# Two-layer transformer with three attention kinds, gated merge and routed experts

A Trainium2 kernel in raw Bass, and a series of changes to it. Each change is traced through the code, then its result is given.

The kernel runs two layers over 256 context and 512 latent positions, streaming weights through a six-slot ring that the sync engine fills as `slot_done` rises. In `heads`, each block of 128 queries passes through 12 units made of 16 maps: the tensor engine computes `scores`, `transposes` and `values`, the vector engine `maxima`, `mix` and `outputs`, and the scalar engine `exps` and `evacuate`. Counting semaphores with opening credits, such as 2 on `exp_done`, 1 on `pt_ev` and 2 on `o_ev`, bound how far each engine may run ahead of the readers of `PS`, `probs`, `probs_t` and `tiny`. `merge_block` then gates three branches into `y_fm`, and an expert loop of four turns with two pairs each selects tokens, runs the experts and combines their results into `x_fm`. In that loop `dc_ev` counts the groups of four copies into `y_ctx`, and `cb_ev` and `cbc_ev` count the combined results taken out of PSUM.

## The inputs

The reference program's inputs, by name, type and shape:

~~~text
x: float32 [1, 512, 1024]
c: float32 [1, 1024]
ctx: float32 [1, 256, 1024]
c_ctx: float32 [1024]
w_mod: float32 [2, 1024, 6144]
b_mod: float32 [2, 6144]
norm1_g: float32 [2, 1024]
w_in: float32 [2, 1024, 5888]
na_rpb: float32 [2, 4, 15, 31]
diff_lambda: float32 [2, 4, 64]
diff_subln_g: float32 [2, 128]
swa_sink: float32 [2, 4]
w_branch_na: float32 [2, 256, 1024]
w_branch_diff: float32 [2, 512, 1024]
w_branch_swa: float32 [2, 256, 1024]
w_out: float32 [2, 1024, 1024]
norm2_g: float32 [2, 1024]
w_router: float32 [2, 1024, 16]
w_expert_gate: float32 [2, 16, 1024, 1024]
w_expert_up: float32 [2, 16, 1024, 1024]
w_expert_down: float32 [2, 16, 1024, 1024]
final_g: float32 [1024]
~~~

## The kernel

This version passes the check below. Parts that the changes do not touch are left out, as marked.

~~~python
import math
from contextlib import ExitStack
import numpy as np
import concourse.bass as bass
from concourse import mybir
D = 1024
KD = D // 128
NC_, NL = 256, 512
NT = NC_ + NL
DEPTH = 2
GRID_W = 64
NE = 16
CAP_L, CAP_C = 2 * NL // NE, 2 * NC_ // NE
SLOT = 2048
RING = 6
NEG = -1.0e30
SCALE = 64 ** -0.5
EPS = 1e-6
FF_HALF = 512
MOD_SLOTS, QK_SLOTS, V_SLOTS, MERGE_SLOTS, OUT_SLOTS, MOE_SLOTS = 24, 8, 4, 16, 4, 12 * NE
QK0 = MOD_SLOTS
V0 = QK0 + QK_SLOTS
# ... lines 23 to 25 left out
LAYER_SLOTS = MOE0 + MOE_SLOTS
TOTAL_SLOTS = DEPTH * LAYER_SLOTS
O_BMOD, O_G1, O_G2, O_SUBG, O_LAM, O_SINK, O_WR = 0, 48, 56, 64, 192, 448, 452
SMALL = O_WR + 128
O_C, O_FG, O_ID, O_IOTA = 0, 16, 24, 152
GLOBAL = O_IOTA + 64
N_Q, N_K = 8, 7
ROPE_BLOCKS = (2, 3, 4, 5, 6, 7, 10, 11, 12, 13, 14)
N_UNITS, N_MAPS = 12, 16
def unit_list():
    units = []
    for h in range(4):
        units.append(("na", h // 2, 8 + h // 2, 64 * h, 64 * h, h, None))
    for h in range(4):
        units.append(("diff", 2 + h, 10 + h, 256 + 128 * h, 256 + 128 * h, None, None))
    for j in range(2):
        for kv in range(2):
            head = 2 * kv + j
            units.append(("swa", 6 + j, 14, 768 + 64 * kv, 768 + 64 * head, 4, head))
    return units
def build(nc, stream, x_in, small_in, global_in, rope_in, mask_in, rpb_in, out):
    f32 = mybir.dt.float32
    ALU = mybir.AluOpType
    ACT = mybir.ActivationFunctionType
    AX = mybir.AxisListType.X
    UNITS = unit_list()
    MAPS = [(u, half) for u in range(N_UNITS) for half in ((0, 1) if UNITS[u][0] == "diff" else (None,))]
    FIRST_MAP = [min(n for n, (v, _) in enumerate(MAPS) if v == u) for u in range(N_UNITS)]
    LAST_MAP = [max(n for n, (v, _) in enumerate(MAPS) if v == u) for u in range(N_UNITS)]
    ctx = ExitStack()
    with ctx:
        def sb(name, shape):
            return ctx.enter_context(nc.sbuf_tensor(name, shape, f32))
        def sem(name):
            return ctx.enter_context(nc.semaphore(name))
        def sems(name):
            return [sem(f"{name}{L}") for L in range(DEPTH)]
# ... lines 63 to 77 left out
        ARENA = 27030
# ... lines 79 to 83 left out
        def carve(at, *dims):
            n = int(np.prod(dims))
            assert at + n <= ARENA, (at, n)
            flat = arena[:, at:at + n]
            if len(dims) == 2:
                flat = flat.rearrange("p (a b) -> p a b", a=dims[0])
            return flat, at + n
# ... lines 91 to 134 left out
        PS = [ctx.enter_context(nc.psum_tensor(f"PS{i}", [128, 1024], f32)) for i in range(4)]
        rpb_scr = [nc.dram_tensor(f"rpb_scr{L}", (60, 64, 128), f32, kind="Internal").ap() for L in range(DEPTH)]
        x_scr = nc.dram_tensor("x_scr", (128, KD, NT), f32, kind="Internal").ap()
# ... lines 138 to 144 left out
        NORMS = 2 * DEPTH + 1
# ... lines 146 to 176 left out
            def __init__(self, engine, s):
                self.engine, self.s, self.count, self.extra = engine, s, 0, 0
            def done(self, ins):
                self.count += 1
                ins.then_inc(self.s, 1)
                self.engine.wait_ge(self.s, self.count + self.extra)
            def enter(self, i, step):
                self.start, self.step, self.extra = self.count, step, i * step
            def leave(self, trips):
                assert self.count - self.start == self.step, (self.count - self.start, self.step)
                self.count, self.extra = self.start + self.step * trips, 0
        def finished(L, slots):
            return RING + L * LAYER_SLOTS + slots
        def pieces(last):
            return [(NC_, NT, 0)] if last else [(0, 512, 0), (512, NT, 512)]
        def segments(last):
            return [(0, NC_, NT, 0)] if last else [(1, 0, NC_, 0), (0, NC_, NT, NC_)]
        def x_final(engine, L):
            engine.wait_ge(cb_ev, 4 + (L + 1) * KD * NE // 2)
            if L < DEPTH - 1:
                engine.wait_ge(cbc_ev, 2 + (L + 1) * 4 * NE // 4)
        block = ctx.enter_context(nc.Block())
        @block.sync
        def _(sp):
            rows = stream.rearrange("s p n -> p s n")
            def load(t, s, rotation):
                sp.wait_ge(slot_done, rotation * RING + s + 1)
                sp.dma_start(ring[:, s:s + 1, :], rows[:, bass.ds(t, 1), :]).then_inc(slot_loaded[s], 16)
            with sp.Fori(0, TOTAL_SLOTS // RING) as i:
                for s in range(RING):
# ... lines 207 to 213 left out
        def _(pool):
            pool.dma_start(x_fm, x_in).then_inc(x_in_s, 16)
            pool.dma_start(glob[:, :], global_in).then_inc(consts_in, 16)
            for L in range(DEPTH):
                last = L == DEPTH - 1
                if L:
                    x_final(pool, L - 1)
                    pool.dma_start(x_scr, x_fm).then_inc(x_saved, 16)
                pool.dma_start(small[:, :], small_in[L]).then_inc(small_in_s[L], 16)
                pool.memset(rpb_pad, 0.0).then_inc(pad_zeroed, 1)
                pool.wait_ge(pad_zeroed, L + 1)
                pool.dma_start(rpb_pad[:, 48:79], rpb_in[L]).then_inc(rpb_in_s[L], 16)
                pool.wait_ge(rpb_in_s[L], 16)
                pool.dma_start(rpb_scr[L], rpb_pad.unsqueeze(1).broadcast_to((60, 64, 128))).then_inc(rpb_out[L], 16)
                pool.dma_start(bias[:, 4, :], mask_in[:, 0:896]).then_inc(bias_in[L], 16)
                pool.dma_start(col_mask, mask_in[:, 896:896 + GRID_W]).then_inc(bias_in[L], 16)
                pool.dma_start(rope, rope_in).then_inc(rope_in_s[L], 16)
                pool.wait_ge(rpb_out[L], 16)
                for h in range(4):
                    for half in range(2):
                        first = (15 * h + 1 - half) * 64 * 128 + GRID_W - 1
                        shifted = bass.AP(rpb_scr[L].tensor, first, [[127, 64], [64 * 128, 14], [1, 64]])
                        dst = bias[64 * half:64 * half + 64, h, :].rearrange("p (r c) -> p r c", c=64)
                        pool.dma_start(dst, shifted).then_inc(bias_in[L], 16)
                def stage_queries(key, first, trips):
                    with pool.Fori(0, trips) as turn:
                        b = turn + BLOCKS_BEFORE[key]
                        for n, (u, _) in enumerate(MAPS):
                            half = 64 * (n % 2)
                            pool.wait_ge(s_mm, b * N_MAPS + n + 1)
                            pool.tensor_copy(q_pad[half:half + 64, n % 2, :],
                                             qk[half:half + 64, UNITS[u][1], bass.ds(turn * 128 + first, 128)]
                                             ).then_inc(q_staged, 1)
                pool.wait_ge(qk_ev[L], N_Q + N_K)
                pool.wait_ge(rope_done[L], len(ROPE_BLOCKS))
                if not last:
                    stage_queries((L, "c"), 0, NC_ // 128)
                stage_queries((L, "l"), NC_, NL // 128)
                pool.wait_ge(y_done[L], KD + 1)
                if L:
                    pool.wait_ge(x_saved, 16)
                pool.dma_start(x_fm, x_scr if L else x_in).then_inc(x_back[L], 16)
        @block.tensor
        def _(pe):
            def take(L, t, rotations=0):
                n = L * LAYER_SLOTS + t
                pe.wait_ge(slot_loaded[n % RING], (rotations + n // RING + 1) * 16)
                return ring[:, n % RING, :]
            def norm_sums(n, last):
                for k in range(KD):
                    pe.wait_ge(sq_done, n * KD + k + 1)
                    for lo, hi, c in pieces(last):
                        m = pe.matmul(PS[2][:, c:c + hi - lo], ones[:, :], sq[:, k % 2, lo:hi],
                                      start=(k == 0), stop=(k == KD - 1))
                    m.then_inc(sum_done, 1)
            def product(tile, weights, moving, last, kn=KD, start=True):
                for k in range(kn):
                    for lo, hi, c in pieces(last):
                        m = pe.matmul(PS[tile][:, c:c + hi - lo], weights[:, 128 * k:128 * k + 128],
                                      moving[:, k, lo:hi], start=(k == 0), stop=(k == kn - 1))
                return m
            def heads(key, trips, n_keys):
                with pe.Fori(0, trips) as turn:
                    b = turn + BLOCKS_BEFORE[key]
                    def scores(n):
                        pe.wait_ge(q_staged, b * N_MAPS + n + 1)
                        pe.wait_ge(exp_done, b * N_MAPS + n + 1)
                        for lo in range(0, n_keys, 512):
                            hi = min(lo + 512, n_keys)
                            m = pe.matmul(PS[n % 2][:, lo:hi], q_pad[:, n % 2, :], qk[:, UNITS[MAPS[n][0]][2], lo:hi],
                                          start=True, stop=True)
                        m.then_inc(s_mm, 1)
                    def transposes(u):
                        if UNITS[u][0] == "diff":
                            pe.wait_ge(mix_done, b * 4 + u - 4 + 1)
                        else:
                            pe.wait_ge(exp_done, b * N_MAPS + FIRST_MAP[u] + 3)
                        pe.wait_ge(pt_ev, b * N_UNITS + u + 1)
                        if u == 0:
                            pe.wait_ge(ot_ev, b + 1)
                        for kb in range(n_keys // 128):
                            m = pe.transpose(PS[2][:, 128 * kb:128 * kb + 128],
                                             probs[:, FIRST_MAP[u] % 4, 128 * kb:128 * kb + 128], ident)
                        m.then_inc(pt_mm, 1)
                    def values(u):
                        kind, qb, kb_, vc, oc, br, sk = UNITS[u]
                        w = 128 if kind == "diff" else 64
                        pe.wait_ge(pt_ev, b * N_UNITS + u + 2)
                        pe.wait_ge(o_ev, b * N_UNITS + u + 1)
                        for kb in range(n_keys // 128):
                            m = pe.matmul(PS[3][:, 512 * (u % 2):512 * (u % 2) + w],
                                          probs_t[:, u % 2, 128 * kb:128 * kb + 128], v_tok[:, kb, vc:vc + w],
                                          start=(kb == 0), stop=(kb == n_keys // 128 - 1))
                        m.then_inc(o_mm, 1)
                    scores(0)
                    for n in range(N_MAPS + 3):
                        if n + 1 < N_MAPS:
                            scores(n + 1)
                        if n - 2 in LAST_MAP:
                            transposes(LAST_MAP.index(n - 2))
                        if n - 3 in LAST_MAP:
                            values(LAST_MAP.index(n - 3))
                    pe.wait_ge(o_norm, b + 1)
                    for k in range(KD):
                        m = pe.transpose(PS[2][:, 128 * k:128 * k + 128], o_tok[:, 128 * k:128 * k + 128], ident)
                    m.then_inc(ot_mm, 1)
                pe.wait_ge(ot_ev, BLOCKS_BEFORE[key] + trips + 1)
            def merge_block(L, j, t, rotations):
                last = L == DEPTH - 1
                wa = take(L, t, rotations)
                pe.wait_ge(br_ev[L], 3 * j + 1)
                product(0, wa[:, 0:1024], h_fm, last).then_inc(gate_mm[L], 1)
                pe.wait_ge(br_ev[L], 3 * j + 2)
                product(1, wa[:, 1024:2048], h_fm, last).then_inc(slot_done, 1)
                wb = take(L, t + 1, rotations)
                pe.wait_ge(br_ev[L], 3 * j + 3)
                product(2, wb[:, 0:1024], h_fm, last).then_inc(gate_mm[L], 1)
                for br, (k0, kn) in enumerate(((0, 2), (2, 4), (6, 2))):
                    pe.wait_ge(gate_ev[L], 3 * j + br + 1)
                    m = product(br, wb[:, 1024 + 128 * k0:2048], o_fm[:, k0:KD, :], last, kn)
                    m.then_inc(slot_done if br == 2 else br_mm[L], 1)
            def expert_up(L, turn, t, tile, lhs, lhs_c, ctx_too):
                passes = (0, 1) if ctx_too else (0,)
                for p in passes:
                    for s in range(4):
                        w = take(L, t + s, 8 * turn) if p == 0 else ring[:, (L * LAYER_SLOTS + t + s) % RING, :]
                        for kk in range(2):
                            k = 2 * s + kk
                            row = w[:, 1024 * kk:1024 * kk + 1024]
                            n_t, width, src, at = ((2, 512, lhs, 0), (4, 256, lhs_c, 512))[p]
                            for g in range(n_t):
                                m = pe.matmul(PS[tile][128 // n_t * g:128 // n_t * (g + 1), at:at + width],
                                              src(k), row[:, width * g:width * (g + 1)],
                                              start=(k == 0), stop=(k == KD - 1))
                        if p == passes[-1]:
                            m.then_inc(slot_done, 1)
            pe.sem_inc(slot_done, RING)
            pe.sem_inc(s_mm, 2)
            pe.sem_inc(pt_mm, N_UNITS)
            pe.sem_inc(o_mm, 2)
            pe.sem_inc(ot_mm, 1)
# ... lines 355 to 357 left out
            for L in range(DEPTH):
# ... lines 359 to 402 left out
                pe.wait_ge(rope_done[L], len(ROPE_BLOCKS))
                if ctx_too:
                    heads((L, "c"), NC_ // 128, NC_)
                heads((L, "l"), NL // 128, NT)
                with pe.Fori(0, 2) as i:
                    for j in range(3):
                        merge_block(L, 3 * i + j, MERGE0 + 2 * j, i)
                for j in (6, 7):
                    merge_block(L, j, MERGE0 + 2 * j, 0)
                pe.wait_ge(y_done[L], KD + 1)
                for s in range(OUT_SLOTS):
                    if s >= 2:
                        pe.wait_ge(out_ev[L], 2 * s - 2)
                    w = take(L, OUT0 + s)
                    for j in (2 * s, 2 * s + 1):
                        m = product(j % 4, w[:, 1024 * (j % 2):1024 * (j % 2) + 1024], y_fm, last)
# ... lines 419 to 450 left out
                with pe.Fori(0, NE // 4) as turn:
                    i = turn + L * (NE // 4)
                    for pair in range(2):
                        pr = i * 2 + pair
                        pe.wait_ge(cb_ev, pr * KD + 4)
                        pe.wait_ge(sel_done, pr + 1)
                        for k in range(KD):
                            for nb in range(4):
# ... lines 459 to 473 left out
                        m.then_inc(st_mm, 1)
                        pe.wait_ge(gat_ev, pr + 1)
                        if ctx_too and pair == 0:
                            pe.wait_ge(gatc_ev, i + 1)
                        t = MOE0 + 24 * pair
                        for par in range(2):
                            q = 2 * pair + par
                            e = i * 4 + q
                            def lhs(k):
                                return xs[:, k, 64 * par:64 * par + 64]
                            def lhs_c(k):
                                return xsc[:, k, 32 * q:32 * q + 32]
# ... lines 486 to 490 left out
                            else:
                                pe.wait_ge(st_ev, pr + 1)
                            expert_up(L, turn, t + 8 * par + 4, 1, lhs, lhs_c, ctx_too)
                        for par in range(2):
# ... lines 495 to 505 left out
                            def lhs(k):
                                at = 128 * (k % 4) + 64 * (k // 4)
                                return hid_t[:, q % 2, at:at + 64]
                            def lhs_c(k):
                                at = 512 + 128 * (k % 2) + 32 * (k // 2)
                                return hid_t[:, q % 2, at:at + 32]
                            expert_up(L, turn, t + 16 + 4 * par, 0 if par else 2, lhs, lhs_c, ctx_too)
                        pe.wait_ge(d_ev, pr * 2 + 2)
                        if ctx_too:
                            pe.wait_ge(dc_ev, pr * 2 + 2)
                        for k in range(KD):
                            pe.wait_ge(cb_ev, pr * KD + k + 1)
                            bank = PS[1 + (k % 4) // 2][:, 512 * (k % 2):512 * (k % 2) + 512]
                            pe.matmul(bank, y_pair[:, 128 * k:128 * k + 128], selw_t, start=True, stop=True
                                      ).then_inc(cb_mm, 1)
                        if ctx_too and pair == 1:
                            for c in range(4):
                                pe.wait_ge(cbc_ev, i * 4 + c + 1)
                                for k in (2 * c, 2 * c + 1):
                                    at = 512 * (c % 2) + 256 * (k % 2)
                                    m = pe.matmul(PS[3][:, at:at + 256], y_ctx[:, 128 * k:128 * k + 128], selcw_t,
                                                  start=True, stop=True)
                                m.then_inc(cbc_mm, 1)
# ... lines 529 to 531 left out
        def _(act):
# ... lines 533 to 553 left out
            def modulation(L):
                for r in range(3):
                    act.wait_ge(slot_done, finished(L, KD * (r + 1)))
                    if r:
                        act.wait_ge(mod_tr[L], r)
                    act.activation(mod_row, PS[0][:, 0:512], ACT.Copy).then_inc(mod_ev[L], 1)
            def heads(key, first, trips, n_keys):
                L = key[0]
                latent = key[1] == "l"
                with act.Fori(0, trips) as turn:
                    b = turn + BLOCKS_BEFORE[key]
                    chain.enter(turn, 4)
                    def exps(n):
                        kind, qb, kb, vc, oc, br, sk = UNITS[MAPS[n][0]]
                        t8 = 8 * (n % 8)
                        nm = tiny[:, t8 + 3:t8 + 4]
                        act.wait_ge(max_done, b * N_MAPS + n + 1)
                        if kind == "diff" or not latent:
                            before = MAPS[(n - 4) % N_MAPS][0] + 1 + (N_UNITS if n >= 4 else 0)
                            act.wait_ge(pt_mm, b * N_UNITS + before)
                            if sk is not None:
                                act.activation(tiny[:, t8 + 6:t8 + 7], sink8[:, sk:sk + 1], ACT.Exp, bias=nm, scale=SCALE)
                            act.activation(probs[:, n % 4, 0:n_keys], PS[n % 2][:, 0:n_keys], ACT.Exp, bias=nm,
                                           scale=SCALE, accum_out=tiny[:, t8 + 4:t8 + 5]).then_inc(exp_done, 1)
                        else:
                            if sk is not None:
                                act.activation(tiny[:, t8 + 6:t8 + 7], sink8[:, sk:sk + 1], ACT.Exp, bias=nm, scale=SCALE)
                            act.activation(probs[:, n % 4, NC_:NT], probs[:, n % 4, NC_:NT], ACT.Exp, bias=nm,
                                           scale=SCALE, accum_out=tiny[:, t8 + 4:t8 + 5])
                            act.activation(probs[:, n % 4, 0:NC_], PS[n % 2][:, 0:NC_], ACT.Exp, bias=nm,
                                           scale=SCALE, accum_out=tiny[:, t8 + 5:t8 + 6]).then_inc(exp_done, 1)
                    def evacuate(u):
                        act.wait_ge(pt_mm, b * N_UNITS + u + 1 + N_UNITS)
                        act.wait_ge(o_mm, b * N_UNITS + u + 1)
                        act.activation(probs_t[:, u % 2, 0:n_keys], PS[2][:, 0:n_keys], ACT.Copy).then_inc(pt_ev, 1)
                    for n in range(N_MAPS + 2):
                        if n < N_MAPS:
                            exps(n)
                        if n - 2 in LAST_MAP:
                            evacuate(LAST_MAP.index(n - 2))
                    act.wait_ge(o_ev, b * N_UNITS + 8 + 2)
                    for h in range(4):
                        chain.done(act.activation(junk[:, :], o_tok[:, 256 + 128 * h:384 + 128 * h], ACT.Square,
                                                  accum_out=ssq[:, h:h + 1]))
                    act.activation(rms4, ssq, ACT.Sqrt, bias=eps_col, scale=1.0 / 128).then_inc(sub_rms, 1)
                    act.wait_ge(ot_mm, b + 2)
                    act.activation(o_fm[:, :, bass.ds(turn * 128 + first, 128)],
                                   PS[2][:, :].rearrange("p (k t) -> p k t", k=KD), ACT.Copy).then_inc(ot_ev, 1)
                chain.leave(trips)
            def merge_block(L, j, done):
                lo = NC_ if L == DEPTH - 1 else 0
                for br in range(3):
                    if br == 1:
                        act.wait_ge(slot_done, done)
                    else:
                        act.wait_ge(gate_mm[L], 2 * j + 1 + br // 2)
                    act.activation(gate[:, br, lo:NT], PS[br][:, 0:NT - lo], ACT.Sigmoid).then_inc(gate_ev[L], 1)
            act.sem_inc(exp_done, 2)
            act.sem_inc(pt_ev, 1)
# ... lines 613 to 615 left out
            for L in range(DEPTH):
# ... lines 617 to 622 left out
                def x_ready_1():
                    if L:
                        x_final(act, L - 1)
                    else:
                        act.wait_ge(x_in_s, 16)
                norm(2 * L, False, x_ready_1, lambda k, v: amp[:, 0, k, v:v + 1], lambda k, v: mod[:, k, v:v + 1], h_fm)
                act.wait_ge(lam_in[L], 1)
                act.activation(tiny[:, 66:68], tiny[:, 66:68], ACT.Exp).then_inc(lam_exp[L], 1)
                act.wait_ge(rpb_out[L], 16)
                for j in range(N_Q + N_K):
# ... lines 633 to 645 left out
                def x_ready_2():
                    act.wait_ge(out_ev[L], KD)
# ... lines 648 to 652 left out
                act.wait_ge(ex_in[L], 1)
                act.activation(ex_t[:, nb0:6, :], ex_t[:, nb0:6, :], ACT.Exp).then_inc(ex_out[L], 1)
                for n, nb in enumerate(range(nb0, 6)):
                    act.wait_ge(ht_mm[L], n + 1)
                    act.activation(h_tok[:, nb, :], PS[n % 2][:, :], ACT.Copy).then_inc(ht_ev[L], 1)
                wide = NT if ctx_too else NL
                with act.Fori(0, NE // 4) as turn:
                    i = turn + L * (NE // 4)
                    for pair in range(2):
                        pr = i * 2 + pair
                        act.wait_ge(gat_mm, pr + 1)
                        act.activation(xs.rearrange("p k s -> p (k s)"), PS[2][:, :], ACT.Copy).then_inc(gat_ev, 1)
                        if ctx_too and pair == 0:
# ... lines 666 to 671 left out
                        for par in range(2):
                            act.wait_ge(hidt_mm, pr * 2 + par + 1)
                            act.activation(hid_t[:, par, 0:wide], PS[3][:, 0:wide], ACT.Copy).then_inc(hidt_ev, 1)
                            act.wait_ge(slot_done, turn * 48 + base + 16 + 4 * par + 4)
# ... lines 676 to 679 left out
            def x_ready_f():
                x_final(act, DEPTH - 1)
            norm(NORMS - 1, True, x_ready_f, lambda k, v: glob[:, O_FG + k:O_FG + k + 1], lambda k, v: zero_col, h_fm)
        @block.vector
        def _(dve):
            chain = Chain(dve, dve_chain)
            done = chain.done
            def norm(n, last, x_ready):
                lo = NC_ if last else 0
                x_ready()
                dve.wait_ge(rms_done, n + 1)
                if n % 2 == 0 and n < NORMS - 1:
                    modulation(n // 2)
                done(dve.reciprocal(rstd[:, lo:NT], rstd[:, lo:NT]))
                for k in range(KD):
                    if k >= 2:
                        dve.wait_ge(h_done, n * KD + k - 1)
                    dve.tensor_tensor(xr[:, k % 2, lo:NT], x_fm[:, k, lo:NT], rstd[:, lo:NT], ALU.mult
                                      ).then_inc(xr_done, 1)
# ... lines 699 to 715 left out
            def lambdas(L):
                init = 0.8 - 0.6 * math.exp(-0.3 * L)
                for n, dst in enumerate((lam_a, lam_b)):
                    a = small[:, O_LAM + 128 * n:O_LAM + 128 * n + 64]
                    b = small[:, O_LAM + 128 * n + 64:O_LAM + 128 * n + 128]
                    done(dve.tensor_tensor(lam_t, a, b, ALU.mult))
                    done(dve.tensor_reduce(dst, lam_t, AX, ALU.add))
                dve.tensor_scalar(sink8, small[:, O_SINK:O_SINK + 4], 1.0 / SCALE, None, ALU.mult)
                g = small[:, O_SUBG:O_SUBG + 128]
                dve.tensor_scalar(g, g, 1.0 - init, None, ALU.mult).then_inc(lam_in[L], 1)
                dve.wait_ge(lam_exp[L], 1)
                dve.tensor_scalar(neg_lam, lam_b, lam_a, -init, ALU.subtract, ALU.add).then_inc(bias_done[L], 1)
            def heads(key, trips, n_keys):
                L = key[0]
                latent = key[1] == "l"
                steps = 0
                for kind, *_ in UNITS:
                    steps += {"na": 4 if latent else 2, "diff": 5, "swa": 5 if latent else 4}[kind]
                with dve.Fori(0, trips) as turn:
                    b = turn + BLOCKS_BEFORE[key]
                    chain.enter(turn, steps + 1)
                    def maxima(n):
                        kind, qb, kb, vc, oc, br, sk = UNITS[MAPS[n][0]]
                        t8 = 8 * (n % 8)
                        mx0, mx1, nm = (tiny[:, t8 + c:t8 + c + 1] for c in (0, 1, 3))
                        dve.wait_ge(s_mm, b * N_MAPS + n + 3)
                        if kind == "diff" or not latent:
                            done(dve.tensor_reduce(mx0, PS[n % 2][:, 0:n_keys], AX, ALU.max))
                        else:
                            before = MAPS[(n - 4) % N_MAPS][0] + 1 + (N_UNITS if n >= 4 else 0)
                            dve.wait_ge(pt_mm, b * N_UNITS + before)
                            shifted = bias[:, br, bass.ds(384 - turn * 128, NL)]
                            done(dve.tensor_tensor(probs[:, n % 4, NC_:NT], PS[n % 2][:, NC_:NT], shifted, ALU.add))
                            dve.tensor_reduce(mx1, PS[n % 2][:, 0:NC_], AX, ALU.max)
                            done(dve.tensor_reduce(mx0, probs[:, n % 4, NC_:NT], AX, ALU.max))
                        both = mx1 if (kind != "diff" and latent) else mx0
                        if sk is not None:
                            done(dve.tensor_scalar(mx0, mx0, both, sink8[:, sk:sk + 1], ALU.max, ALU.max))
                            dve.tensor_scalar(nm, mx0, -SCALE, None, ALU.mult).then_inc(max_done, 1)
                        else:
                            dve.tensor_scalar(nm, mx0, both, -SCALE, ALU.max, ALU.mult).then_inc(max_done, 1)
                    def mix(u):
                        n = FIRST_MAP[u]
                        dve.wait_ge(exp_done, b * N_MAPS + n + 4)
                        s0 = tiny[:, 8 * (n % 8) + 4:8 * (n % 8) + 5]
                        s1 = tiny[:, 8 * ((n + 1) % 8) + 4:8 * ((n + 1) % 8) + 5]
                        r1 = tiny[:, 8 * ((n + 1) % 8) + 5:8 * ((n + 1) % 8) + 6]
                        coef = tiny[:, 8 * ((n + 1) % 8) + 6:8 * ((n + 1) % 8) + 7]
                        done(dve.reciprocal(r1, s1))
                        done(dve.tensor_scalar(coef, r1, s0, neg_lam, ALU.mult, ALU.mult))
                        dve.scalar_tensor_tensor(out=probs[:, n % 4, 0:n_keys], in0=probs[:, (n + 1) % 4, 0:n_keys],
                                                 scalar=coef, in1=probs[:, n % 4, 0:n_keys], op0=ALU.mult, op1=ALU.add
                                                 ).then_inc(mix_done, 1)
                    def outputs(u):
                        kind, qb, kb, vc, oc, br, sk = UNITS[u]
                        w = 128 if kind == "diff" else 64
                        t8 = 8 * (FIRST_MAP[u] % 8)
                        s0, s1, s2, rs = (tiny[:, t8 + c:t8 + c + 1] for c in (4, 5, 6, 7))
                        dve.wait_ge(o_mm, b * N_UNITS + u + 3)
                        if u == 0:
                            dve.wait_ge(ot_mm, b + 1)
                        if kind == "diff":
                            done(dve.reciprocal(rs, s0))
                        else:
                            if latent and sk is not None:
                                done(dve.tensor_scalar(s0, s0, s1, s2, ALU.add, ALU.add))
                            elif latent:
                                done(dve.tensor_scalar(s0, s0, s1, None, ALU.add))
                            elif sk is not None:
                                done(dve.tensor_scalar(s0, s0, s2, None, ALU.add))
                            done(dve.reciprocal(rs, s0))
                        dve.tensor_scalar(o_tok[:, oc:oc + w], PS[3][:, 512 * (u % 2):512 * (u % 2) + w], rs, None, ALU.mult
                                          ).then_inc(o_ev, 1)
                    for n in range(N_MAPS + 4):
                        if n < N_MAPS:
                            maxima(n)
                        if n - 1 in LAST_MAP and UNITS[LAST_MAP.index(n - 1)][0] == "diff":
                            mix(LAST_MAP.index(n - 1))
                        if n - 4 in LAST_MAP:
                            outputs(LAST_MAP.index(n - 4))
                    dve.wait_ge(sub_rms, b + 1)
                    done(dve.reciprocal(rr4, rms4))
                    dve.wait_ge(o_ev, b * N_UNITS + N_UNITS + 2)
                    for h in range(4):
                        o = o_tok[:, 256 + 128 * h:384 + 128 * h]
                        ins = dve.scalar_tensor_tensor(out=o, in0=o, scalar=rr4[:, h:h + 1],
                                                       in1=small[:, O_SUBG:O_SUBG + 128], op0=ALU.mult, op1=ALU.mult)
                    ins.then_inc(o_norm, 1)
                    if chain.count - chain.start != chain.step:
                        raise AssertionError((key, chain.count - chain.start, chain.step))
                chain.leave(trips)
            def merge_block(L, j, finish):
                lo = NC_ if L == DEPTH - 1 else 0
                dve.wait_ge(y_done[L], j + 1)
                for br in range(3):
                    if br == 2:
                        dve.wait_ge(slot_done, finish)
                    else:
                        dve.wait_ge(br_mm[L], 2 * j + 1 + br)
                    dve.tensor_tensor(term[:, br, lo:NT], gate[:, br, lo:NT], PS[br][:, 0:NT - lo], ALU.mult
                                      ).then_inc(br_ev[L], 1)
                dve.wait_ge(br_ev[L], 3 * j + 6)
                done(dve.tensor_tensor(term[:, 0, lo:NT], term[:, 0, lo:NT], term[:, 1, lo:NT], ALU.add))
                dst = y_fm[:, bass.ds(j, 1), lo:NT]
                dve.tensor_tensor(dst, term[:, 0:1, lo:NT], term[:, 2:3, lo:NT], ALU.add).then_inc(y_done[L], 1)
            dve.sem_inc(o_ev, 2)
            dve.sem_inc(cb_ev, 4)
            dve.sem_inc(cbc_ev, 2)
# ... lines 824 to 828 left out
            for L in range(DEPTH):
# ... lines 830 to 836 left out
                def x_ready_1():
                    if L == 0:
                        dve.wait_ge(x_in_s, 16)
# ... lines 840 to 842 left out
                for n, j in enumerate(ROPE_BLOCKS):
# ... lines 844 to 849 left out
                    done(dve.tensor_tensor(rot, rot, rope[:, 1, :], ALU.mult))
                    dve.tensor_tensor(v, v, rot, ALU.add).then_inc(rope_done[L], 1)
                for nb in range(NT // 128):
                    if nb < NT // 128 - 1:
# ... lines 854 to 858 left out
                dve.wait_ge(bias_in[L], 16 * 10)
                table = bias[:, 0:4, :].rearrange("p h (r c) -> p (h r) c", c=GRID_W)
                done(dve.scalar_tensor_tensor(out=table, in0=table, scalar=1.0 / SCALE,
                                              in1=col_mask.unsqueeze(1).broadcast_to((128, 56, GRID_W)),
                                              op0=ALU.mult, op1=ALU.add))
                if ctx_too:
                    heads((L, "c"), NC_ // 128, NC_)
                heads((L, "l"), NL // 128, NT)
                dve.sem_inc(br_ev[L], 3)
                dve.sem_inc(y_done[L], 1)
                with dve.Fori(0, 2) as i:
                    chain.enter(i, 3)
                    for j in range(3):
                        merge_block(L, 3 * i + j, finished(L, MERGE0 + 2 * j + 2) + i * 6)
                chain.leave(2)
                for j in (6, 7):
# ... lines 875 to 917 left out
                with dve.Fori(0, NE // 4) as turn:
                    i = turn + L * (NE // 4)
                    chain.enter(turn, 3 if ctx_too else 2)
                    for pair in range(2):
                        pr = i * 2 + pair
                        dve.wait_ge(st_mm, pr + 1)
                        if ctx_too and pair == 0:
                            four = selc.rearrange("p n (e s) -> p n e s", s=CAP_C)
# ... lines 926 to 936 left out
                        dve.tensor_tensor(selw.rearrange("p n (e s) -> p n e s", s=CAP_L), two, aff2, ALU.mult
                                          ).then_inc(sel_done, 1)
                        dve.wait_ge(st_mm, pr + 2)
                        if ctx_too and pair == 0:
                            dve.tensor_copy(selcw_t, PS[1][:, 512:768])
                        dve.tensor_copy(selw_t, PS[1][:, 0:512]).then_inc(st_ev, 1)
                        base = finished(L, MOE0 + 24 * pair)
                        for par in range(2):
                            dve.wait_ge(g_ev, pr * 2 + par + 1)
                            dve.wait_ge(slot_done, turn * 48 + base + 8 * par + 8)
                            dve.tensor_tensor(hid[:, par, 0:wide], silu[:, par, 0:wide], PS[1][:, 0:wide], ALU.mult
                                              ).then_inc(hid_done, 1)
                        if ctx_too:
                            for par in range(2):
                                q = 2 * pair + par
                                dve.wait_ge(slot_done, turn * 48 + base + 16 + 4 * par + 4)
                                for g in range(4):
                                    ins = dve.tensor_copy(y_ctx[32 * q:32 * q + 32, 256 * g:256 * g + 256],
                                                          PS[0 if par else 2][32 * g:32 * g + 32, 512:768])
                                ins.then_inc(dc_ev, 1)
                        for k in range(KD):
                            dve.wait_ge(cb_mm, pr * KD + k + 1)
                            bank = PS[1 + (k % 4) // 2][:, 512 * (k % 2):512 * (k % 2) + 512]
                            dve.scalar_tensor_tensor(out=x_fm[:, k, NC_:NT], in0=bank, scalar=mod[:, 40 + k, 0:1],
# ... lines 961 to 974 left out
def shape_tables():
# ... lines 976 to 981 left out
    rope = np.stack([np.tile(np.cos(ang), (2, 1)), np.tile(np.sin(ang) * sign, (2, 1))], axis=1).astype(f)
# ... lines 983 to 988 left out
def feature_blocks(w):
    k = w.shape[0] // 128
    return w.reshape(k, 128, -1, 128).transpose(2, 1, 0, 3).reshape(-1, 128, k * 128)
# ... lines 992 to 1016 left out
def columns(v):
    return v.reshape(-1, 128).T
def kernel(**inputs):
# ... lines 1020 to 1027 left out
    def rep(v):
        return np.broadcast_to(v.reshape(1, -1), (128, v.size))
# ... lines 1030 to 1040 left out
    args = [nc.dram_tensor(k, v.shape, mybir.dt.from_np(v.dtype), kind="ExternalInput").ap()
            for k, v in arrays.items()]
    out = nc.dram_tensor("out_fm", (128, KD, NL), mybir.dt.float32, kind="ExternalOutput").ap()
# ... lines 1044 to 1048 left out
~~~

## The check

Each version is built for the chip and then run in the instruction-level simulator with its race detector on. The run must end, and the outputs must be finite and agree with the reference within bounds. A version can fail by a data race (a PSUM bank conflict among them), a semaphore race, a deadlock, NaN or inf, wrong values, a read of memory that it has not written, or a refusal by the build. The simulator fills memory that was never written with NaN and refuses most reads of bytes that still belong to an earlier tile.

## Change 1, to the kernel above

~~~diff
--- before.py
+++ after.py
@@ -563,34 +563,35 @@
                 with act.Fori(0, trips) as turn:
                     b = turn + BLOCKS_BEFORE[key]
                     chain.enter(turn, 4)
-                    def exps(n):
-                        kind, qb, kb, vc, oc, br, sk = UNITS[MAPS[n][0]]
-                        t8 = 8 * (n % 8)
-                        nm = tiny[:, t8 + 3:t8 + 4]
-                        act.wait_ge(max_done, b * N_MAPS + n + 1)
-                        if kind == "diff" or not latent:
-                            before = MAPS[(n - 4) % N_MAPS][0] + 1 + (N_UNITS if n >= 4 else 0)
-                            act.wait_ge(pt_mm, b * N_UNITS + before)
-                            if sk is not None:
-                                act.activation(tiny[:, t8 + 6:t8 + 7], sink8[:, sk:sk + 1], ACT.Exp, bias=nm, scale=SCALE)
-                            act.activation(probs[:, n % 4, 0:n_keys], PS[n % 2][:, 0:n_keys], ACT.Exp, bias=nm,
-                                           scale=SCALE, accum_out=tiny[:, t8 + 4:t8 + 5]).then_inc(exp_done, 1)
-                        else:
-                            if sk is not None:
-                                act.activation(tiny[:, t8 + 6:t8 + 7], sink8[:, sk:sk + 1], ACT.Exp, bias=nm, scale=SCALE)
-                            act.activation(probs[:, n % 4, NC_:NT], probs[:, n % 4, NC_:NT], ACT.Exp, bias=nm,
-                                           scale=SCALE, accum_out=tiny[:, t8 + 4:t8 + 5])
-                            act.activation(probs[:, n % 4, 0:NC_], PS[n % 2][:, 0:NC_], ACT.Exp, bias=nm,
-                                           scale=SCALE, accum_out=tiny[:, t8 + 5:t8 + 6]).then_inc(exp_done, 1)
+                    def exps(u):
+                        kind, qb, kb, vc, oc, br, sk = UNITS[u]
+                        for n in range(FIRST_MAP[u], LAST_MAP[u] + 1):
+                            t8 = 8 * (n % 8)
+                            nm = tiny[:, t8 + 3:t8 + 4]
+                            act.wait_ge(max_done, b * N_MAPS + n + 1)
+                            if kind == "diff" or not latent:
+                                before = MAPS[(n - 4) % N_MAPS][0] + 1 + (N_UNITS if n >= 4 else 0)
+                                act.wait_ge(pt_mm, b * N_UNITS + before)
+                                if sk is not None:
+                                    act.activation(tiny[:, t8 + 6:t8 + 7], sink8[:, sk:sk + 1], ACT.Exp, bias=nm, scale=SCALE)
+                                act.activation(probs[:, n % 4, 0:n_keys], PS[n % 2][:, 0:n_keys], ACT.Exp, bias=nm,
+                                               scale=SCALE, accum_out=tiny[:, t8 + 4:t8 + 5]).then_inc(exp_done, 1)
+                            else:
+                                if sk is not None:
+                                    act.activation(tiny[:, t8 + 6:t8 + 7], sink8[:, sk:sk + 1], ACT.Exp, bias=nm, scale=SCALE)
+                                act.activation(probs[:, n % 4, NC_:NT], probs[:, n % 4, NC_:NT], ACT.Exp, bias=nm,
+                                               scale=SCALE, accum_out=tiny[:, t8 + 4:t8 + 5])
+                                act.activation(probs[:, n % 4, 0:NC_], PS[n % 2][:, 0:NC_], ACT.Exp, bias=nm,
+                                               scale=SCALE, accum_out=tiny[:, t8 + 5:t8 + 6]).then_inc(exp_done, 1)
                     def evacuate(u):
                         act.wait_ge(pt_mm, b * N_UNITS + u + 1 + N_UNITS)
                         act.wait_ge(o_mm, b * N_UNITS + u + 1)
                         act.activation(probs_t[:, u % 2, 0:n_keys], PS[2][:, 0:n_keys], ACT.Copy).then_inc(pt_ev, 1)
-                    for n in range(N_MAPS + 2):
-                        if n < N_MAPS:
-                            exps(n)
-                        if n - 2 in LAST_MAP:
-                            evacuate(LAST_MAP.index(n - 2))
+                    for u in range(N_UNITS):
+                        exps(u)
+                        if u:
+                            evacuate(u - 1)
+                    evacuate(N_UNITS - 1)
                     act.wait_ge(o_ev, b * N_UNITS + 8 + 2)
                     for h in range(4):
                         chain.done(act.activation(junk[:, :], o_tok[:, 256 + 128 * h:384 + 128 * h], ACT.Square,
~~~

The scalar engine's `heads` loop now runs per unit: `exps(u)` covers all maps of a unit, and `evacuate(u - 1)` follows it, one unit behind. Two things are to be checked: whether every wait in `exps(u)` and `evacuate(u - 1)` can be met by the tensor and vector engines' unchanged map-by-map orders, and whether each `probs_t` half is rewritten only after `values` has read it.

`exps(u)` still runs maps 0 to 15 in order, so only the evacuations move. `evacuate(u - 1)` needs `transposes(u - 1)`, which the tensor engine issues after `scores(LAST_MAP[u - 1] + 3)`. With `act.sem_inc(exp_done, 2)`, `scores(m)` needs exponentials through map m - 2, here the first map of unit u, which `exps(u)` has just issued. A diff unit's transposes also need `mix(u - 1)`, which stands behind the maxima of that same map. Inside `exps(u)` the `pt_mm` wait names the unit of map n - 4, which is u - 2 or earlier, or a unit of the previous block. `transposes(u - 2)` asks for the first map of unit u - 1 and for `evacuate(u - 3)`, both earlier in the scalar order. No circle forms.

`evacuate(u)` writes `probs_t[:, u % 2, 0:n_keys]` after `act.wait_ge(o_mm, b * N_UNITS + u + 1)`. Two credits make that `values` through unit u - 2, the last reader of the same half. At u = 0 it covers unit 10 of the previous block, also half 0. Neither half is overwritten early.

Verdict: it passes the check.

Result: the version passed the check.

## Change 2, to the kernel above

This one passes the check and is taken as given; a later change starts from it.

~~~diff
--- before.py
+++ after.py
@@ -734,26 +734,27 @@
                 with dve.Fori(0, trips) as turn:
                     b = turn + BLOCKS_BEFORE[key]
                     chain.enter(turn, steps + 1)
-                    def maxima(n):
-                        kind, qb, kb, vc, oc, br, sk = UNITS[MAPS[n][0]]
-                        t8 = 8 * (n % 8)
-                        mx0, mx1, nm = (tiny[:, t8 + c:t8 + c + 1] for c in (0, 1, 3))
-                        dve.wait_ge(s_mm, b * N_MAPS + n + 3)
-                        if kind == "diff" or not latent:
-                            done(dve.tensor_reduce(mx0, PS[n % 2][:, 0:n_keys], AX, ALU.max))
-                        else:
-                            before = MAPS[(n - 4) % N_MAPS][0] + 1 + (N_UNITS if n >= 4 else 0)
-                            dve.wait_ge(pt_mm, b * N_UNITS + before)
-                            shifted = bias[:, br, bass.ds(384 - turn * 128, NL)]
-                            done(dve.tensor_tensor(probs[:, n % 4, NC_:NT], PS[n % 2][:, NC_:NT], shifted, ALU.add))
-                            dve.tensor_reduce(mx1, PS[n % 2][:, 0:NC_], AX, ALU.max)
-                            done(dve.tensor_reduce(mx0, probs[:, n % 4, NC_:NT], AX, ALU.max))
-                        both = mx1 if (kind != "diff" and latent) else mx0
-                        if sk is not None:
-                            done(dve.tensor_scalar(mx0, mx0, both, sink8[:, sk:sk + 1], ALU.max, ALU.max))
-                            dve.tensor_scalar(nm, mx0, -SCALE, None, ALU.mult).then_inc(max_done, 1)
-                        else:
-                            dve.tensor_scalar(nm, mx0, both, -SCALE, ALU.max, ALU.mult).then_inc(max_done, 1)
+                    def maxima(u):
+                        kind, qb, kb, vc, oc, br, sk = UNITS[u]
+                        for n in range(FIRST_MAP[u], LAST_MAP[u] + 1):
+                            t8 = 8 * (n % 8)
+                            mx0, mx1, nm = (tiny[:, t8 + c:t8 + c + 1] for c in (0, 1, 3))
+                            dve.wait_ge(s_mm, b * N_MAPS + n + 3)
+                            if kind == "diff" or not latent:
+                                done(dve.tensor_reduce(mx0, PS[n % 2][:, 0:n_keys], AX, ALU.max))
+                            else:
+                                before = MAPS[(n - 4) % N_MAPS][0] + 1 + (N_UNITS if n >= 4 else 0)
+                                dve.wait_ge(pt_mm, b * N_UNITS + before)
+                                shifted = bias[:, br, bass.ds(384 - turn * 128, NL)]
+                                done(dve.tensor_tensor(probs[:, n % 4, NC_:NT], PS[n % 2][:, NC_:NT], shifted, ALU.add))
+                                dve.tensor_reduce(mx1, PS[n % 2][:, 0:NC_], AX, ALU.max)
+                                done(dve.tensor_reduce(mx0, probs[:, n % 4, NC_:NT], AX, ALU.max))
+                            both = mx1 if (kind != "diff" and latent) else mx0
+                            if sk is not None:
+                                done(dve.tensor_scalar(mx0, mx0, both, sink8[:, sk:sk + 1], ALU.max, ALU.max))
+                                dve.tensor_scalar(nm, mx0, -SCALE, None, ALU.mult).then_inc(max_done, 1)
+                            else:
+                                dve.tensor_scalar(nm, mx0, both, -SCALE, ALU.max, ALU.mult).then_inc(max_done, 1)
                     def mix(u):
                         n = FIRST_MAP[u]
                         dve.wait_ge(exp_done, b * N_MAPS + n + 4)
@@ -786,13 +787,14 @@
                             done(dve.reciprocal(rs, s0))
                         dve.tensor_scalar(o_tok[:, oc:oc + w], PS[3][:, 512 * (u % 2):512 * (u % 2) + w], rs, None, ALU.mult
                                           ).then_inc(o_ev, 1)
-                    for n in range(N_MAPS + 4):
-                        if n < N_MAPS:
-                            maxima(n)
-                        if n - 1 in LAST_MAP and UNITS[LAST_MAP.index(n - 1)][0] == "diff":
-                            mix(LAST_MAP.index(n - 1))
-                        if n - 4 in LAST_MAP:
-                            outputs(LAST_MAP.index(n - 4))
+                    for u in range(N_UNITS):
+                        maxima(u)
+                        if u and UNITS[u - 1][0] == "diff":
+                            mix(u - 1)
+                        if u >= 2:
+                            outputs(u - 2)
+                    outputs(N_UNITS - 2)
+                    outputs(N_UNITS - 1)
                     dve.wait_ge(sub_rms, b + 1)
                     done(dve.reciprocal(rr4, rms4))
                     dve.wait_ge(o_ev, b * N_UNITS + N_UNITS + 2)
~~~

## Change 3, on top of change 2

This one passes the check and is taken as given; later changes start from it.

~~~diff
--- before.py
+++ after.py
@@ -305,14 +305,15 @@
                                           probs_t[:, u % 2, 128 * kb:128 * kb + 128], v_tok[:, kb, vc:vc + w],
                                           start=(kb == 0), stop=(kb == n_keys // 128 - 1))
                         m.then_inc(o_mm, 1)
-                    scores(0)
-                    for n in range(N_MAPS + 3):
-                        if n + 1 < N_MAPS:
-                            scores(n + 1)
-                        if n - 2 in LAST_MAP:
-                            transposes(LAST_MAP.index(n - 2))
-                        if n - 3 in LAST_MAP:
-                            values(LAST_MAP.index(n - 3))
+                    issued = 0
+                    for u in range(N_UNITS):
+                        while issued <= LAST_MAP[min(u + 1, N_UNITS - 1)]:
+                            scores(issued)
+                            issued += 1
+                        transposes(u)
+                        if u:
+                            values(u - 1)
+                    values(N_UNITS - 1)
                     pe.wait_ge(o_norm, b + 1)
                     for k in range(KD):
                         m = pe.transpose(PS[2][:, 128 * k:128 * k + 128], o_tok[:, 128 * k:128 * k + 128], ident)
@@ -519,6 +520,7 @@
                             pe.matmul(bank, y_pair[:, 128 * k:128 * k + 128], selw_t, start=True, stop=True
                                       ).then_inc(cb_mm, 1)
                         if ctx_too and pair == 1:
+                            pe.wait_ge(dc_ev, i * 4 + 4)
                             for c in range(4):
                                 pe.wait_ge(cbc_ev, i * 4 + c + 1)
                                 for k in (2 * c, 2 * c + 1):
@@ -563,34 +565,35 @@
                 with act.Fori(0, trips) as turn:
                     b = turn + BLOCKS_BEFORE[key]
                     chain.enter(turn, 4)
-                    def exps(n):
-                        kind, qb, kb, vc, oc, br, sk = UNITS[MAPS[n][0]]
-                        t8 = 8 * (n % 8)
-                        nm = tiny[:, t8 + 3:t8 + 4]
-                        act.wait_ge(max_done, b * N_MAPS + n + 1)
-                        if kind == "diff" or not latent:
-                            before = MAPS[(n - 4) % N_MAPS][0] + 1 + (N_UNITS if n >= 4 else 0)
-                            act.wait_ge(pt_mm, b * N_UNITS + before)
-                            if sk is not None:
-                                act.activation(tiny[:, t8 + 6:t8 + 7], sink8[:, sk:sk + 1], ACT.Exp, bias=nm, scale=SCALE)
-                            act.activation(probs[:, n % 4, 0:n_keys], PS[n % 2][:, 0:n_keys], ACT.Exp, bias=nm,
-                                           scale=SCALE, accum_out=tiny[:, t8 + 4:t8 + 5]).then_inc(exp_done, 1)
-                        else:
-                            if sk is not None:
-                                act.activation(tiny[:, t8 + 6:t8 + 7], sink8[:, sk:sk + 1], ACT.Exp, bias=nm, scale=SCALE)
-                            act.activation(probs[:, n % 4, NC_:NT], probs[:, n % 4, NC_:NT], ACT.Exp, bias=nm,
-                                           scale=SCALE, accum_out=tiny[:, t8 + 4:t8 + 5])
-                            act.activation(probs[:, n % 4, 0:NC_], PS[n % 2][:, 0:NC_], ACT.Exp, bias=nm,
-                                           scale=SCALE, accum_out=tiny[:, t8 + 5:t8 + 6]).then_inc(exp_done, 1)
+                    def exps(u):
+                        kind, qb, kb, vc, oc, br, sk = UNITS[u]
+                        for n in range(FIRST_MAP[u], LAST_MAP[u] + 1):
+                            t8 = 8 * (n % 8)
+                            nm = tiny[:, t8 + 3:t8 + 4]
+                            act.wait_ge(max_done, b * N_MAPS + n + 1)
+                            if kind == "diff" or not latent:
+                                before = MAPS[(n - 4) % N_MAPS][0] + 1 + (N_UNITS if n >= 4 else 0)
+                                act.wait_ge(pt_mm, b * N_UNITS + before)
+                                if sk is not None:
+                                    act.activation(tiny[:, t8 + 6:t8 + 7], sink8[:, sk:sk + 1], ACT.Exp, bias=nm, scale=SCALE)
+                                act.activation(probs[:, n % 4, 0:n_keys], PS[n % 2][:, 0:n_keys], ACT.Exp, bias=nm,
+                                               scale=SCALE, accum_out=tiny[:, t8 + 4:t8 + 5]).then_inc(exp_done, 1)
+                            else:
+                                if sk is not None:
+                                    act.activation(tiny[:, t8 + 6:t8 + 7], sink8[:, sk:sk + 1], ACT.Exp, bias=nm, scale=SCALE)
+                                act.activation(probs[:, n % 4, NC_:NT], probs[:, n % 4, NC_:NT], ACT.Exp, bias=nm,
+                                               scale=SCALE, accum_out=tiny[:, t8 + 4:t8 + 5])
+                                act.activation(probs[:, n % 4, 0:NC_], PS[n % 2][:, 0:NC_], ACT.Exp, bias=nm,
+                                               scale=SCALE, accum_out=tiny[:, t8 + 5:t8 + 6]).then_inc(exp_done, 1)
                     def evacuate(u):
                         act.wait_ge(pt_mm, b * N_UNITS + u + 1 + N_UNITS)
                         act.wait_ge(o_mm, b * N_UNITS + u + 1)
                         act.activation(probs_t[:, u % 2, 0:n_keys], PS[2][:, 0:n_keys], ACT.Copy).then_inc(pt_ev, 1)
-                    for n in range(N_MAPS + 2):
-                        if n < N_MAPS:
-                            exps(n)
-                        if n - 2 in LAST_MAP:
-                            evacuate(LAST_MAP.index(n - 2))
+                    for u in range(N_UNITS):
+                        exps(u)
+                        if u:
+                            evacuate(u - 1)
+                    evacuate(N_UNITS - 1)
                     act.wait_ge(o_ev, b * N_UNITS + 8 + 2)
                     for h in range(4):
                         chain.done(act.activation(junk[:, :], o_tok[:, 256 + 128 * h:384 + 128 * h], ACT.Square,
~~~

## Change 4, on top of change 3

~~~diff
--- before.py
+++ after.py
@@ -512,15 +512,12 @@
                                 return hid_t[:, q % 2, at:at + 32]
                             expert_up(L, turn, t + 16 + 4 * par, 0 if par else 2, lhs, lhs_c, ctx_too)
                         pe.wait_ge(d_ev, pr * 2 + 2)
-                        if ctx_too:
-                            pe.wait_ge(dc_ev, pr * 2 + 2)
                         for k in range(KD):
                             pe.wait_ge(cb_ev, pr * KD + k + 1)
                             bank = PS[1 + (k % 4) // 2][:, 512 * (k % 2):512 * (k % 2) + 512]
                             pe.matmul(bank, y_pair[:, 128 * k:128 * k + 128], selw_t, start=True, stop=True
                                       ).then_inc(cb_mm, 1)
                         if ctx_too and pair == 1:
-                            pe.wait_ge(dc_ev, i * 4 + 4)
                             for c in range(4):
                                 pe.wait_ge(cbc_ev, i * 4 + c + 1)
                                 for k in (2 * c, 2 * c + 1):
~~~

Both tensor-engine waits on `dc_ev` are removed, the one before the latent combine matmuls and the one before the context combine matmuls. Two things are to be checked: whether the vector engine's copies out of `PS[2][..., 512:768]` are ordered before the combine matmuls that write that bank, and whether `y_ctx` is complete before the context combine reads it.

For `par` 0 the vector engine copies `PS[2][32 * g:32 * g + 32, 512:768]` into `y_ctx`, and `ins.then_inc(dc_ev, 1)`, on the last of the four copies, is their own report. The combine matmul for k = 3 writes `PS[2][:, 512:1024]`, the same 2 KiB bank on all partitions. Its remaining waits are `d_ev` and `cb_ev`. `cb_ev` must reach `pr * KD + 4`; at `pr` = 0 that is 4, which `dve.sem_inc(cb_ev, 4)` supplies at the start. The scalar engine's branch waits for the same `slot_done` count, `turn * 48 + base + 16 + 4 * par + 4`, so it runs beside the copies.

`y_ctx` itself is safe. In pair 1 the k = 7 matmul needs `cb_ev` at `pr * KD + 8`, four results of this pair taken out, and the vector engine does that behind its copies.

The break is therefore at k = 3 of the first pair: the matmul may write the bank while the copy of partitions 0 to 31 reads it. The Trainium skill's page "PSUM — Partial Sum Buffer" makes that a collision, and `start=True` overwrites the wanted columns.

Verdict: it fails with a data race.

Result: the version failed with a data race.

~~~text
PsumBankConflict: PSUM bank conflict (core 0): PE WRITE(PS2) and the earlier DVE READ(PS2) both use PSUM bank 5, partitions 0-31, and nothing orders them: the earlier instruction is DVE instruction #754 and engine PE is only synchronized with DVE instructions through #753. Two engines may not access one 2048-byte PSUM bank within the same 32-partition quadrant at the same time, reads included and whether or not their bytes overlap (here partitions 0-31 on DVE and 0-127 on PE): the bank is one single-ported RAM per partition and the hardware does not arbitrate. On trn2 the NEFF runs to completion and NRT reports TRAINIUM_NC_ERROR_TYPE_PSUM_COLLISION (NRT_EXEC_COMPLETED_WITH_ERR, code 1004), a colliding read can return corrupted data and a colliding Activation or DVE write is mostly dropped; measured for every pairing of a PE write, an Activation read or write and a DVE read or write in one block, clean across quadrants and across banks. Order the two with a semaphore wait, or put them on different banks. (neuron-cc's scheduler fences such pairs, in a pass concourse does not run; Tile serializes the accesses to each PSUM bank.)
[cut]
~~~

## Change 5, on top of change 3

~~~diff
--- before.py
+++ after.py
@@ -249,7 +249,7 @@
                 if not last:
                     stage_queries((L, "c"), 0, NC_ // 128)
                 stage_queries((L, "l"), NC_, NL // 128)
-                pool.wait_ge(y_done[L], KD + 1)
+                pool.wait_ge(y_done[L], KD)
                 if L:
                     pool.wait_ge(x_saved, 16)
                 pool.dma_start(x_fm, x_scr if L else x_in).then_inc(x_back[L], 16)
@@ -337,7 +337,7 @@
                 passes = (0, 1) if ctx_too else (0,)
                 for p in passes:
                     for s in range(4):
-                        w = take(L, t + s, 8 * turn) if p == 0 else ring[:, (L * LAYER_SLOTS + t + s) % RING, :]
+                        w = take(L, t + s, 8 * i) if p == 0 else ring[:, (L * LAYER_SLOTS + t + s) % RING, :]
                         for kk in range(2):
                             k = 2 * s + kk
                             row = w[:, 1024 * kk:1024 * kk + 1024]
@@ -410,7 +410,7 @@
                         merge_block(L, 3 * i + j, MERGE0 + 2 * j, i)
                 for j in (6, 7):
                     merge_block(L, j, MERGE0 + 2 * j, 0)
-                pe.wait_ge(y_done[L], KD + 1)
+                pe.wait_ge(y_done[L], KD)
                 for s in range(OUT_SLOTS):
                     if s >= 2:
                         pe.wait_ge(out_ev[L], 2 * s - 2)
@@ -512,8 +512,6 @@
                                 return hid_t[:, q % 2, at:at + 32]
                             expert_up(L, turn, t + 16 + 4 * par, 0 if par else 2, lhs, lhs_c, ctx_too)
                         pe.wait_ge(d_ev, pr * 2 + 2)
-                        if ctx_too:
-                            pe.wait_ge(dc_ev, pr * 2 + 2)
                         for k in range(KD):
                             pe.wait_ge(cb_ev, pr * KD + k + 1)
                             bank = PS[1 + (k % 4) // 2][:, 512 * (k % 2):512 * (k % 2) + 512]
@@ -811,7 +809,6 @@
                 chain.leave(trips)
             def merge_block(L, j, finish):
                 lo = NC_ if L == DEPTH - 1 else 0
-                dve.wait_ge(y_done[L], j + 1)
                 for br in range(3):
                     if br == 2:
                         dve.wait_ge(slot_done, finish)
@@ -870,7 +867,6 @@
                     heads((L, "c"), NC_ // 128, NC_)
                 heads((L, "l"), NL // 128, NT)
                 dve.sem_inc(br_ev[L], 3)
-                dve.sem_inc(y_done[L], 1)
                 with dve.Fori(0, 2) as i:
                     chain.enter(i, 3)
                     for j in range(3):
~~~

The initial `y_done` credit and the wait in `merge_block` go, other `y_done` waits drop by one, `expert_up` passes `8 * i` to `take`, and the per-pair `dc_ev` wait goes. Two things are to be checked: whether the `slot_loaded` count `take` awaits matches the wanted slot's load in each layer, and whether `PS[2][..., 512:768]` is copied to `y_ctx` before combine matmuls overwrite it.

In layer 0 `i` equals `turn`, so `take` awaits the right load. In layer 1 `i` is `turn + 4`, which adds 32 rotations, or 192 slots, to an `n` that already holds `L * LAYER_SLOTS`; the first awaited load is stream entry `TOTAL_SLOTS`, past the end. For the copy, k = 3 writes `PS[2][:, 512:1024]` under a `cb_ev` count of 4 at `pr` = 0, which the opening credit meets, so it too is unordered. Both faults lie in expert loops, behind layer 0's merge.

In `merge_block` with j = 0, the last add reads `term[:, 0:1, lo:NT]` and raises only `y_done`. For j = 1 the next vector instruction writes `term[:, 0, lo:NT]` after `br_mm` reaches 3. That count follows `br_ev` 6, the multiplications before the add, and gates from the scalar engine; `done` covers only the first add.

The Trainium skill's page "VectorE: DVE Perf Modes" says that a held instruction starts only when all earlier ones have finished, and that one that is not held starts earlier. With every operand starting in quadrant 0 this one is not held; held or not, no wait or explicit drain orders it after the last add, so the write to `term` races the read.

Verdict: it fails with a data race.

Result: the version failed with a data race.

~~~text
RaceCondition: Single-core race (core 0)
WRITE(arena) without proper synchronization with prior op READ(arena) which is DVE instruction #648, but this WRITE is only synchronized with DVE instructions through #647.
Prior Instruction I-7291 : DVE TensorTensor out=[dt.float32@arena_set:R[DVE_tmp_7296][[27030, 128], [1, 768]]] in=[dt.float32@arena_set+8448:[[27030, 128], [1, 768]], dt.float32@arena_set+9984:[[27030, 128], [1, 768]]] op=AluOpType.add  update:S[y_done0]++1
Current Instruction I-7305 : DVE TensorTensor wait:S[br_mm0]>=R[DVE_tmp_7302] out=[dt.float32@arena_set+8448:[[27030, 128], [1, 768]]] in=[dt.float32@arena_set+6144:[[27030, 128], [1, 768]], dt.float32@PS0_set:[[1024, 128], [1, 768]]] op=AluOpType.mult  update:S[br_ev0]++1
~~~

## Change 6, on top of change 3

~~~diff
--- before.py
+++ after.py
@@ -305,15 +305,14 @@
                                           probs_t[:, u % 2, 128 * kb:128 * kb + 128], v_tok[:, kb, vc:vc + w],
                                           start=(kb == 0), stop=(kb == n_keys // 128 - 1))
                         m.then_inc(o_mm, 1)
-                    issued = 0
-                    for u in range(N_UNITS):
-                        while issued <= LAST_MAP[min(u + 1, N_UNITS - 1)]:
-                            scores(issued)
-                            issued += 1
-                        transposes(u)
-                        if u:
-                            values(u - 1)
-                    values(N_UNITS - 1)
+                    scores(0)
+                    for n in range(N_MAPS + 3):
+                        if n + 1 < N_MAPS:
+                            scores(n + 1)
+                        if n - 2 in LAST_MAP:
+                            transposes(LAST_MAP.index(n - 2))
+                        if n - 3 in LAST_MAP:
+                            values(LAST_MAP.index(n - 3))
                     pe.wait_ge(o_norm, b + 1)
                     for k in range(KD):
                         m = pe.transpose(PS[2][:, 128 * k:128 * k + 128], o_tok[:, 128 * k:128 * k + 128], ident)
@@ -520,7 +519,6 @@
                             pe.matmul(bank, y_pair[:, 128 * k:128 * k + 128], selw_t, start=True, stop=True
                                       ).then_inc(cb_mm, 1)
                         if ctx_too and pair == 1:
-                            pe.wait_ge(dc_ev, i * 4 + 4)
                             for c in range(4):
                                 pe.wait_ge(cbc_ev, i * 4 + c + 1)
                                 for k in (2 * c, 2 * c + 1):
~~~

The tensor engine's `heads` loop returns to map-by-map order, while the scalar and vector engines stay per unit, and the `dc_ev` wait directly before the context combine is removed. Two things are to be checked: whether the three orders admit no circular wait among `exp_done`, `mix_done`, `pt_ev` and `o_ev`, and whether the remaining `dc_ev` wait orders every `y_ctx` write before the context combine.

On the tensor engine `transposes(u)` follows `scores(LAST_MAP[u] + 3)` and `values(u)` follows `scores(LAST_MAP[u] + 4)`. Two credits on `exp_done` turn these into exponentials through `LAST_MAP[u] + 1` and `LAST_MAP[u] + 2`. `evacuate(u)` follows `exps(u + 1)`, which holds the first; `outputs(u)` follows `maxima(u + 2)`, which reaches the second. `mix(u)` follows `maxima(u + 1)`, whose scores end by `LAST_MAP[u] + 2`, ahead of `transposes(u)`. One credit on `pt_ev` asks `evacuate(u - 1)` of `transposes(u)`, and that stands behind `exps(u)`. Two on `o_ev` ask `outputs(u - 2)` of `values(u)`, and that stands behind `maxima(u)`. Each wait points to earlier work.

`y_ctx` is written for two pairs of two `par` values, four copies each, and the last of each four raises `dc_ev`: four per turn. The remaining wait in pair 1 asks for `pr * 2 + 2` with `pr` = 2i + 1, which is 4i + 4. VectorE queues are strict FIFO by the Trainium skill's page "PSUM — Partial Sum Buffer", so all sixteen copies precede the context combine.

Verdict: it passes the check.

Result: the version passed the check.
